# A change to a kernel

A Trainium2 kernel in Tile. Each change is traced through the code before it is run; then its result is given, and at the end why.

## The inputs

From the reference program:

~~~python
D_MODEL = 1024
BATCH = 1
SEQ = 256
DEPTH = 1
HEAD_DIM = 64
MIX_WIDTH = D_MODEL
RWKV_WIDTH = MIX_WIDTH // 2
MOBA_WIDTH = MIX_WIDTH - RWKV_WIDTH
RWKV_HEADS = RWKV_WIDTH // HEAD_DIM
MOBA_HEADS = MOBA_WIDTH // HEAD_DIM
DECAY_LORA = max(32, int(round(1.8 * D_MODEL ** 0.5 / 32)) * 32)
AAA_LORA = max(32, int(round(1.8 * D_MODEL ** 0.5 / 32)) * 32)
GATE_LORA = max(32, int(round(0.6 * D_MODEL ** 0.8 / 32)) * 32)
RWKV_LN_EPS = 64e-5
RWKV_PROJ = 3 * RWKV_WIDTH + DECAY_LORA + AAA_LORA + GATE_LORA
MOBA_PROJ = 3 * MOBA_WIDTH
IN_COLS = RWKV_PROJ + MOBA_PROJ
MOBA_BLOCK = 256
MOBA_TOPK = 3
MOBA_QUERY_CHUNK = 16
N_EXPERTS = 32
TOP_K = 4
D_FF = D_MODEL
SWIGLU_LIMIT = 7.0
SWIGLU_ALPHA = 1.702
EXPERT_ROWS = 128
NORM_EPS = 1e-6
N_MIXERS = 2
N_MEM = 256
MEM_HEADS = 4
MEM_HD = 64
SB_HEADS = 12
SB_HD = 64
SB_BLOCK = 128
HG_HEADS = 6
HG_DK = 128
HG_DV = 128
HG_CHUNK = 64
D_FF_2 = 4 * D_MODEL
D_MIX = SB_HEADS * SB_HD + MEM_HEADS * MEM_HD
LN_EPS = 1e-5
def setup_inputs(seed=0):
    out = dict(first_inputs(seed))
    for name, value in second_inputs(seed + 1).items():
        if name != "x":
            out[name + "_2"] = value
    return out
def setup_inputs(seed=0):
    import zlib
    import numpy as np
    out = dict(_drawn_inputs(seed))
    spreads = {}
    factors = {'norm1_g': 3.438,
     'rwkv_w_up': 8.0,
     'rwkv_k_k': 25.269,
     'rwkv_k_a': 3.539,
     'rwkv_ln_g': 18.589,
     'rwkv_ln_b': 45.591,
     'q_norm_g': 8.0,
     'k_norm_g': 8.0,
     'b_router': 30.878,
     'b_gate_up': 62.231,
     'b_down': 64.0,
     'ln_ffn_b_2': 2.782,
     'norm2_g': 4.894}
    for name, (base, spread) in spreads.items():
        noise = np.random.default_rng([zlib.crc32(name.encode()), seed]).standard_normal(out[name].shape)
        drawn = base * np.exp(spread * noise) if base else spread * noise
        out[name] = __import__('jax').numpy.asarray(drawn.astype(out[name].dtype))
    for name, factor in factors.items():
        out[name] = (out[name] * factor).astype(out[name].dtype)
    return out
~~~

## The kernel

This version passes the check below. Parts that the changes do not touch are left out, as marked.

~~~python
import math
from contextlib import ExitStack
import numpy as np
import concourse.bass as bass
import concourse.tile as tile
from concourse.bass import ds
from concourse import mybir
F32 = mybir.dt.float32
F32R = mybir.dt.float32r
BF16 = mybir.dt.bfloat16
I32 = mybir.dt.int32
AF = mybir.ActivationFunctionType
OP = mybir.AluOpType
AX = mybir.AxisListType
PSUM = bass.MemoryType.PSUM
T, D = 256, 1024
NE, CAP = 32, 64
# ... lines 18 to 23 stand in the diff
    n = 0
    for name, w in (("c", 8), ("g1", 8), ("g2", 8), ("mu", 15), ("w0", 4), ("a0", 4), ("kk", 4), ("ka", 4), ("rk", 4),
                    ("lng", 4), ("lnb", 4), ("g3", 8), ("b3", 8), ("qg", 1), ("kg", 1)):
        VC[name] = (n, w)
        n += w
    return n
NV = _cols()
CA = {}
CB = {}
def _consts():
# ... lines 34 to 37 left out
    a = [
        ("ident", p == f),
        ("ones", np.ones((128, 128))),
        ("lt", p < f),
        ("ngt", -1.0 * (p > f)),
        ("nones", -np.ones((128, 128))),
        ("neg", np.where(p < f, 0.0, -1e30)),
        ("iota", np.broadcast_to(f % 64, (128, 128))),
        ("sel32", p % 32 == np.arange(32)[None, :]),
# ... lines 47 to 50 left out
    b = [
# ... lines 52 to 57 left out
        ("blk16", same16),
        ("e16", p % 16 == np.arange(16)[None, :]),
# ... lines 60 to 64 left out
    for lst, col in ((a, CA), (b, CB)):
# ... lines 66 to 69 left out
        out.append(np.ascontiguousarray(np.concatenate([v.astype(np.float32) for _, v in lst], 1)))
# ... lines 71 to 74 left out
class InOrder:
    def __init__(self, tc, last=None):
        self.tc, self.last = tc, last
    def _keep(self, i):
        if self.last is not None:
# ... lines 80 to 84 left out
    def matmul(self, *a, **k):
        return self._keep(self.tc.nc.tensor.matmul(*a, **k))
    def transpose(self, *a, **k):
        return self._keep(self.tc.nc.tensor.transpose(*a, **k))
class Kernel:
    def __init__(self, tc, A, out):
        self.tc, self.nc, self.A, self.out = tc, tc.nc, A, out
        self.ne = NE
        self.es = ExitStack()
    def pool(self, name, bufs=1, side=None, es=None, **kw):
        return (es or self.es).enter_context(self.tc.tile_pool(name=name, bufs=bufs, side=side, **kw))
    def psum(self, name="ps", chain=False):
        return (self.ppr if chain else self.pps).tile([128, 512], F32, tag="ps", name=name)
    def stream(self, src, rows, cols, pool=None, pieces=1):
        t = (pool or self.ring).tile([128, 4096], F32, tag="w", name="w")
        v = t[:, :rows * cols].rearrange("p (k f) -> p k f", k=rows)
        n = rows // pieces
        for i in range(0, rows, n):
            self.last_dma = self.nc.sync.dma_start(v[:, i:i + n], src[:, i:i + n]).ins
        return v
    def split(self, pool, src, n, name, eng):
        hi = pool.tile([128, n], F32R, tag=name + "h", name=name + "h")
        lo = pool.tile([128, n], F32R, tag=name + "l", name=name + "l")
        self.nc.scalar.activation(hi, src, AF.Copy)
        eng.tensor_tensor(lo, src, hi.bitcast(F32), op=OP.subtract)
        return hi, lo
    def run(self):
        with self.es:
# ... lines 113 to 117 left out
            with ExitStack() as ep:
# ... lines 119 to 122 left out
                with self.tc.issue_after(self.last_chunk):
                    self.w3 = [self.stream(w_in[:, :, c * 512:(c + 1) * 512], 8, 512) for c in range(2)]
# ... lines 125 to 129 left out
    def setup(self):
# ... lines 131 to 146 left out
        self.gate2 = cp.tile([128, D], F32, tag="gate2", name="gate2")
# ... lines 148 to 153 left out
    def v(self, name, i=None):
        o, w = VC[name]
        return self.vec[:, o:o + w] if i is None else self.vec[:, o + i:o + i + 1]
    def k(self, name):
        o, w = CA[name]
        return self.ca[:, o:o + w]
# ... lines 160 to 164 left out
    def rsqrt(self, out, src, eps=None, scale=1.0, refine=None):
        ACT, DVE = self.nc.scalar, self.nc.vector
        w = out.shape[1]
        if eps is None:
            ACT.activation(out, src, AF.Ln, scale=scale)
        else:
            ACT.activation(out, src, AF.Ln, bias=self.eps(eps)[:out.shape[0]], scale=scale)
        ACT.activation(out, out, AF.Exp, scale=-0.5)
        if refine:
            m = refine.tile([128, 2, w], F32, tag=f"nwt{w}", name="nwt", bufs=2)
            DVE.tensor_scalar(m[:, 0], src, scale, eps, op0=OP.mult, op1=OP.add)
# ... lines 176 to 188 left out
    def expert_bias(self, pool):
        nc, A = self.nc, self.A
        ACT, DVE = nc.scalar, nc.vector
        DVE.tensor_copy(self.selb, self.k("sel32")[0:96])
# ... lines 193 to 195 left out
        for i in range(3):
            r = slice(32 * i, 32 * i + 32)
            ACT.activation(self.bgu[r], t[r], AF.Copy)
            if i < 2:
                DVE.tensor_tensor(t[32 * i + 32:32 * i + 64], t[r], self.bgu[r], op=OP.subtract)
    def phase1(self):
        nc, tc, A = self.nc, self.tc, self.A
        PE, ACT, DVE, POOL = nc.tensor, nc.scalar, nc.vector, nc.gpsimd
        ident, x1, xm, rs = self.k("ident"), self.x1, self.xm, self.rs
        right = lambda name, es, bufs=1: self.pool(name, bufs=bufs, side="right", es=es)
        e1s, e2s, e3s, eL, eA = (ExitStack() for _ in range(5))
        p1 = right("p1", e1s)
        for e in (1e-6, 64e-5, 1e-5):
            self.eps(e)
        scw = self.gate2[:, 0:512].rearrange("p (k m) -> p k m", k=8)
        POOL.memset(scw, 0.0)
        sg = p1.tile([128, 8], F32, tag="sg", name="sg")
        ACT.activation(sg, self.v("c"), AF.Sigmoid)
        DVE.tensor_tensor(scw[:, :, 32], sg, self.v("c"), op=OP.mult)
        bada = self.gate2[0:13, 512:1024]
        nc.sync.dma_start(bada[1:13], A["b_ada"])
        self.xs = ExitStack()
# ... lines 218 to 224 stand in the diff
                w = self.stream(A["w_ada"][:, i * 512:(i + 1) * 512].rearrange("(k p) f -> p k f", p=128), 8, 512)
                for k in range(8):
                    j = k % 4
                    PE.matmul(ps[32 * j:32 * j + 32, :], scw[:, k, 32 - i:64 - i], w[:, k, :],
                              start=n == 0 and 0 < k < 4, stop=n == len(cis) - 1 and k >= 4, skip_group_check=True)
# ... lines 230 to 257 stand in the diff
            for j in range(4):
                PE.matmul(ps[:, 4 * j:4 * j + 4], r[:, cols(j)], self.k("sel32")[:, i0:i0 + 4], start=True,
                          stop=True, skip_group_check=True)
# ... lines 261 to 268 stand in the diff
        self.rsqrt(rs, ss, 1e-6, 1.0 / D, p1)
        for a in range(2):
            DVE.tensor_scalar(xn[:, a], x1[:, a], rs[:, a:a + 1], None, op0=OP.mult)
        xT = []
        for k in range(8):
            if k % 2 == 0:
                ps = self.psum("xt", chain=True)
# ... lines 276 to 278 left out
            xT.append(o)
        ic = lambda t: t.rearrange("p (i j) -> p i j", j=4)
        scale1, shift1 = (p1.tile([128, 8], F32, tag=n, name=n) for n in ("scale1", "shift1"))
# ... lines 282 to 286 left out
        big = lambda n: (pe2 if n in ("gv", "rT", "vT") else pe3).tile([128, 4, T], F32, tag=n, name=n)
        X, Y = lend(0), lend(1)
        eH = ExitStack()
        ph = right("ph", eH)
        hh = ph.tile([128, 8, T], F32R, tag="hh", name="hh")
        hl = ph.tile([128, 8, T], F32R, tag="hl", name="hl")
        for g in range(2):
            pv = ada_col(ra if g == 0 else ada_rows((1, 3)), 0)
# ... lines 295 to 297 left out
            for k in range(4 * g, 4 * g + 4):
                hf = pxn.tile([128, T], F32, tag="hf", name="hf", bufs=4)
                if k % 2:
                    ACT.activation(hf, xT[k], AF.Identity, scale=scale1[:, k:k + 1], bias=shift1[:, k:k + 1])
                else:
                    DVE.tensor_scalar(hf, xT[k], scale1[:, k:k + 1], shift1[:, k:k + 1], op0=OP.mult, op1=OP.add)
                ACT.activation(hh[:, k], hf, AF.Copy)
                (POOL if k % 2 else DVE).tensor_tensor(hl[:, k], hf, hh[:, k].bitcast(F32), op=OP.subtract)
# ... lines 306 to 311 left out
        def wsplit(pool, src, ncols):
            nsp[0] += 1
            return self.split(pool, src, ncols, "ws", POOL if nsp[0] % 4 == 0 else DVE)
        def dense_T(src, ncols, tiles, consume):
            w = self.stream(src, 8, ncols)
            banks = [self.psum("pj") for _ in range((len(tiles) + 1) // 2)]
            for k in range(8):
                wh, wl = wsplit(pws, w[:, k, :], ncols)
                for i, (c0, m) in enumerate(tiles):
                    o = banks[i // 2][:m, (i % 2) * 256:(i % 2) * 256 + 256]
                    PE.matmul(o, wh[:, c0:c0 + m], hh[:, k], start=k == 0 and i % 2 == 0, stop=False,
                              skip_group_check=True)
                    PE.matmul(o, wh[:, c0:c0 + m], hl[:, k], start=False, stop=False, skip_group_check=True)
                    PE.matmul(o, wl[:, c0:c0 + m], hh[:, k], start=False, stop=k == 7, skip_group_check=True)
            for i, (c0, m) in enumerate(tiles):
                consume(i, banks[i // 2][:m, (i % 2) * 256:(i % 2) * 256 + 256], m)
        def dense_N(src, consume, then=lambda: None):
            w = self.stream(src, 8, 512)
# ... lines 330 to 341 left out
        omu = p1.tile([128, 15], F32, tag="omu", name="omu")
        DVE.tensor_scalar(omu, self.v("mu"), -1.0, 1.0, op0=OP.mult, op1=OP.add)
        pms = [pa.tile([128, T + 1], F32, tag=f"pm{i}", name=f"pm{i}") for i in range(3)]
        for t in pms:
            POOL.memset(t[:, 0:1], 0.0)
        npm = [0]
        def shift_mix(dst, ps, m, mi):
            pm = pms[npm[0] % 3]
            npm[0] += 1
            ACT.activation(pm[:m, 1:T + 1], ps, AF.Copy, scale=self.v("mu", mi)[:m])
            DVE.scalar_tensor_tensor(dst, ps, omu[:m, mi:mi + 1], pm[:m, 0:T], op0=OP.mult, op1=OP.add)
        xwa = pa.tile([128, T], F32, tag="xwa", name="xwa")
        xg = pa.tile([80, 2, T], F32, tag="xg", name="xg")
# ... lines 355 to 365 left out
        for dst, rows, col in ((sig, slice(0, 64), "w0"), (av, slice(64, 128), "a0")):
            for h in range(2):
                ps = self.psum("lo", chain=True)
                for j in range(2):
                    m = 2 * h + j
                    PE.matmul(ps[:, j * 256:(j + 1) * 256], wua[rows, m * 128:(m + 1) * 128], xwa[rows], start=True,
                              stop=True)
                    ACT.activation(dst[:, m], ps[:, j * 256:(j + 1) * 256], AF.Sigmoid, bias=self.v(col, m))
        for h in range(2):
            ps = self.psum("g", chain=True)
# ... lines 376 to 380 left out
            ACT.activation(gv[:, 2 * h:2 * h + 2].rearrange("p a b -> p (a b)"), ps, AF.Copy)
        rT, kT, vT = big("rT"), X[:, 2], big("vT")
        four = [(128 * i, 128) for i in range(4)]
        for dst, c0, mi in ((kT, 512, 4), (rT, 0, 0), (vT, 1024, 8)):
            dense_T(w_in[:, :, c0:c0 + 512], 512, four,
                    lambda i, ps, m, dst=dst, mi=mi: shift_mix(dst[:, i], ps, m, mi + i))
# ... lines 387 to 391 left out
        aT, bT, ktT, rtT, prod = sig, av, kn, G, rT
        ge = p1.tile([128, 4, 4], F32, tag="ge", name="ge")
        oka = p1.tile([128, 4], F32, tag="oka", name="oka")
# ... lines 395 to 397 left out
        for g in ((0, 2), (2, 4)):
# ... lines 399 to 402 left out
            for j, m in enumerate(ms):
                ACT.activation(sq[:, j * 256:(j + 1) * 256], kT[:, m], AF.Square, scale=self.v("kk", m))
            ps = self.psum("n2", chain=True)
# ... lines 406 to 408 left out
            for j, m in enumerate(ms):
                DVE.scalar_tensor_tensor(kn[:, m], kT[:, m], self.v("kk", m), sq[:, j * 256:(j + 1) * 256],
                                         op0=OP.mult, op1=OP.mult)
            kf = tmp("kf")
            for j, m in enumerate(ms):
                ACT.activation(kf[:, j * 256:(j + 1) * 256], av[:, m], AF.Identity, scale=self.v("ka", m),
                               bias=oka[:, m:m + 1])
            DVE.tensor_tensor(fl(kT, g), fl(kT, g), kf, op=OP.mult)
            e1, e2, e3 = tmp("e1"), tmp("e2"), tmp("e3")
            ACT.activation(e1, fl(G, g), AF.Exp, scale=-DECAY_C)
            DVE.tensor_copy(ge[:, g[0]:g[1]], e1.rearrange("p (a c t) -> p a c t", a=2, c=4)[:, :, :, 63])
            ACT.activation(e2, fl(G, g), AF.Exp, scale=DECAY_C)
            POOL.tensor_tensor(e3, fl(G, g), fl(sig, g), op=OP.subtract)
            ACT.activation(e3, e3, AF.Exp, scale=-DECAY_C)
# ... lines 423 to 425 left out
            POOL.tensor_tensor(fl(ktT, g), fl(kT, g), e2, op=OP.mult)
            POOL.tensor_tensor(fl(rtT, g), fl(rT, g), e1, op=OP.mult)
        eL.close()
        eB, eC = ExitStack(), ExitStack()
        pb = self.pool("pb", es=eB)
        blk16, e16, idd = self.kb("blk16"), self.kb("e16"), self.kb("idd")
        v4 = lambda ap: ap.rearrange("p (h q) -> p h q", h=4)
        h8 = lambda t: t.rearrange("p (h d) -> p h d", h=8)
        bc = lambda m, n: self.kb(m)[:, None, :].to_broadcast([128, n, 128])
# ... lines 435 to 437 left out
        def pairs(lhs, rhs, tt, name):
            for p in range(2):
                r = slice(64 * p, 64 * p + 64)
                ps = self.psum(name, chain=True)
                for m in range(4):
                    PE.matmul(ps[:, m * 128:(m + 1) * 128], lhs[r, m, tt], rhs[r, m, tt], start=True, stop=True,
                              skip_group_check=True)
                yield p, v4(ps)
        def sub(s):
            tt = slice(s * 128, s * 128 + 128)
            L16 = pb.tile([128, 8, 128], F32, tag="L16", name="L16")
            Lof = pb.tile([128, 8, 128], F32, tag="Lof", name="Lof", bufs=2)
# ... lines 450 to 484 stand in the diff
        DVE.tensor_scalar(qg, self.v("qg"), 0.125, None, op0=OP.mult)
        pq = right("pq", eH)
        turn = []
        def qk_norm(dst, gain):
            def f(a, ps):
                qs = pq.tile([128, 512], F32, tag="mqs", name="mqs", bufs=2)
                ACT.activation(qs, ps, AF.Copy)
# ... lines 492 to 497 left out
                DVE.tensor_tensor(h8(qs), h8(qs), r2[:, :, None].to_broadcast([128, 8, 64]), op=OP.mult)
                turn.append((dst, gain, a, qs))
            return f
        def turned():
            for dst, gain, a, qs in turn:
                pt = self.psum("mt")
                for m in range(4):
                    PE.transpose(pt[:, m * 128:(m + 1) * 128], qs[:, m * 128:(m + 1) * 128], ident)
                ACT.activation(dst[:, :, a * 128:(a + 1) * 128], pt.rearrange("p (m t) -> p m t", m=4), AF.Copy,
                               scale=gain)
            turn.clear()
        dense_N(w_in[:, :, 1824:2336], qk_norm(qn, qg))
        dense_N(w_in[:, :, 2336:2848], qk_norm(kn2, self.v("kg")), turned)
# ... lines 511 to 517 stand in the diff
        with tc.issue_after(self.last_dma):
            for c in range(4):
                r = slice(256 * c, 256 * c + 256)
                nc.sync.dma_start(wr[:, 2 * c:2 * c + 2], A["w_router"][r].rearrange("(p k) e -> p k e", k=2))
                nc.sync.dma_start(sc2[:, 2 * c:2 * c + 2], A["norm2_g"][r].rearrange("(p k) -> p k", k=2))
            nc.sync.dma_start(cvec, A["b_router"].partition_broadcast(128))
        pv = ada_col(r1, 6, by_run)
        DVE.scalar_tensor_tensor(ic(sc2), pv[:, 2:4], 1.0, ic(sc2), op0=OP.add, op1=OP.mult)
        DVE.tensor_copy(ic(sh2), pv[:, 0:2])
        ps = self.psum("cv")
        for k in range(8):
            PE.matmul(ps[:, 0:NE], sh2[:, k:k + 1].to_broadcast([128, 128]), wr[:, k], start=k == 0, stop=k == 7)
# ... lines 530 to 536 stand in the diff
            tt = slice(s * 128, s * 128 + 128)
            nat = {}
            R = (Y[:, 3] if s else kT).rearrange("p m t -> p (m t)").rearrange("p (h a j) -> p h a j", h=8, a=2)
            for n, src in (("v", vT), ("a", aT), ("b", bT), ("k", ktT)):
                if n in ("b", "k"):
                    d = pb1.tile([128, 4, 128], F32, tag="dc", name="dc")
                    for m in range(4):
                        DVE.tensor_tensor(d[:, m].rearrange("p (c t) -> p c t", c=2),
                                          src[:, m, tt].rearrange("p (c t) -> p c t", c=2),
                                          ge[:, m, 2 * s:2 * s + 2, None].to_broadcast([128, 2, 64]), op=OP.mult)
                ps = self.psum("tr", chain=True)
                for m in range(4):
                    PE.transpose(ps[:, m * 128:(m + 1) * 128], d[:, m] if n in ("b", "k") else src[:, m, tt], ident)
                if n == "a":
                    ACT.activation(R[:, :, 0, :], h8(ps), AF.Copy)
                else:
                    t = pb1.tile([128, 512], F32, tag=f"n{n}", name=f"n{n}", bufs=2 if n == "b" else 1)
                    ACT.activation(t, ps, AF.Copy)
                    nat[n] = t
            Lak, Lrk = big4("Lak"), big4("Lrk")
            Lrb = (pb1 if s else pb).tile([128, 8, 128], F32, tag="Lrb" if s else "L16", name="Lrb")
            for dst, l, r, mk in ((Lak, ktT, aT, "mak"), (Lrk, ktT, rtT, "mrk"), (Lrb, bT, rtT, "mrk")):
                for p, ps in pairs(l, r, tt, "lk"):
                    DVE.tensor_tensor(par(dst, p), ps, bc(mk, 4), op=OP.mult)
            ps = self.psum("lv", chain=True)
            for h in range(8):
                PE.matmul(ps[:, h * 64:(h + 1) * 64], Lak[:, h], nat["v"][:, h * 64:(h + 1) * 64], start=True,
                          stop=True, skip_group_check=True)
            ACT.activation(R[:, :, 1, :], h8(ps), AF.Copy)
            ps = self.psum("yv", chain=True)
            for h in range(8):
                PE.matmul(ps[half(h), (h // 2) * 128:(h // 2) * 128 + 128], nat["v"][:, h * 64:(h + 1) * 64], Lrk[:, h],
                          start=True, stop=True, skip_group_check=True)
            ACT.activation(yr[:, :, tt], v4(ps), AF.Copy)
            for c in range(2):
                if 2 * s + c > 2:
                    break
                cr = slice(64 * c, 64 * c + 64)
                ps = self.psum("zk", chain=True)
                for h in range(8):
                    hc = slice(h * 64, (h + 1) * 64)
                    PE.matmul(ps[half(h), (h // 2) * 64:(h // 2) * 64 + 64], nat["k"][cr, hc], nat["v"][cr, hc],
                              start=True, stop=True, skip_group_check=True)
                z = zs[2 * s + c] = pb1.tile([128, 256], F32, tag=f"z{2 * s + c}", name="z")
# ... lines 581 to 594 stand in the diff
            for hf in range(2):
                for dst, l, r in ((Ft, Lof, D2), (Rp, D2, R2)):
                    ps = self.psum("f", chain=True)
                    for h in range(4):
                        PE.matmul(ps[:, h * 128:(h + 1) * 128], l[:, 4 * hf + h], r[:, 4 * hf + h], start=True,
                                  stop=True, skip_group_check=True)
                    ACT.activation(dst[:, 4 * hf:4 * hf + 4], v4(ps), AF.Copy)
            U = Rp
            for it in range(3):
                Un = big4("U")
                for hf in range(2):
                    hsl = slice(4 * hf, 4 * hf + 4)
                    ps = self.psum("u", chain=True)
                    for h in range(4):
                        PE.matmul(ps[:, h * 128:(h + 1) * 128], Ft[:, 4 * hf + h], U[:, 4 * hf + h], start=True,
                                  stop=True, skip_group_check=True)
                    DVE.tensor_tensor(Un[:, hsl], v4(ps), Rp[:, hsl], op=OP.add)
# ... lines 612 to 614 left out
        py, yq = {}, []
        for s in range(2):
            parts2[s] = sub2(s)
        for s in range(2):
            nb, R, Lrb = parts2[s]
            tt = slice(s * 128, s * 128 + 128)
            U = solve(s)
            for c in range(2):
# ... lines 623 to 626 left out
                pz = self.psum("z", chain=True)
                for h in range(8):
                    hc = slice(h * 64, (h + 1) * 64)
                    PE.matmul(pz[half(h), (h // 2) * 64:(h // 2) * 64 + 64], nb[cr, hc], U[cr, h, 64:128],
                              start=h < 2, stop=False, skip_group_check=True)
                    if ch:
                        PE.matmul(pz[half(h), 256 + (h // 2) * 64:256 + (h // 2) * 64 + 64], U[cr, h, 0:64], nb[cr, hc],
                                  start=False, stop=True, skip_group_check=True)
                z = zs[ch]
                DVE.tensor_tensor(z, z, pz[:, 0:256], op=OP.add)
                if ch:
                    M = pb1.tile([128, 4, 64], F32, tag=f"M{ch}", name="M")
                    dg = pb1.tile([128, 4, 64], F32, tag="dg", name="dg")
                    POOL.tensor_tensor(dg, idd[:, None, :].to_broadcast([128, 4, 64]),
                                       ge[:, :, ch:ch + 1].to_broadcast([128, 4, 64]), op=OP.mult)
                    DVE.tensor_tensor(M, v4(pz[:, 256:512]), dg, op=OP.add)
                    pst = self.psum("state", chain=True)
                    for h in range(8):
                        PE.matmul(pst[half(h), (h // 2) * 64:(h // 2) * 64 + 64], M[half(h), h // 2],
                                  S[half(h), (h // 2) * 64:(h // 2) * 64 + 64], start=True, stop=True,
                                  skip_group_check=True)
                    DVE.tensor_tensor(z, z, pst[:, 0:256], op=OP.add)
                S = z
                yq.append((ch + 1, S))
            ps = self.psum("rp", chain=True)
            for h in range(8):
                PE.matmul(ps[half(h), (h // 2) * 128:(h // 2) * 128 + 128], U[:, h, 0:64], Lrb[:, h], start=True,
                          stop=True, skip_group_check=True)
            DVE.tensor_tensor(rtT[:, :, tt], v4(ps), rtT[:, :, tt], op=OP.add)
            py[s] = self.psum("y", chain=True)
            for h in range(8):
                PE.matmul(py[s][half(h), (h // 2) * 128:(h // 2) * 128 + 128], U[:, h, 64:128], Lrb[:, h], start=h < 2,
                          stop=False, skip_group_check=True)
            while yq and yq[0][0] // 2 == s:
                n, S_ = yq.pop(0)
                for h in range(8):
                    o = (h // 2) * 128 + (n % 2) * 64
                    PE.matmul(py[s][half(h), o:o + 64], S_[half(h), (h // 2) * 64:(h // 2) * 64 + 64],
                              rtT[half(h), h // 2, n * 64:(n + 1) * 64], start=False, stop=True, skip_group_check=True)
# ... lines 666 to 670 left out
        def moba_soft(hd):
            hp, h = hd // 2, hd % 2
            sl = slice(64 * h, 64 * h + 64)
            sc = self.psum("sc")
            PE.matmul(sc[:, 0:128], qn[sl, hp, 0:128], kn2[sl, hp, 0:128], start=True, stop=True)
            PE.matmul(sc[:, 128:384], qn[sl, hp, 128:256], kn2[sl, hp, 0:256], start=True, stop=True)
            s = sm[hd] = pmb.tile([128, 384], F32, tag="s", name="s")
            DVE.scalar_tensor_tensor(s, dist, 2.0 ** -(hd + 1), sc[:, 0:384], op0=OP.mult, op1=OP.add)
            st = pmb.tile([128, 6], F32, tag="st", name="st")
            for a, f in enumerate(parts_):
# ... lines 681 to 683 left out
            for a, f in enumerate(parts_):
                DVE.tensor_scalar(s[:, f], s[:, f], st[:, 4 + a:5 + a], None, op0=OP.mult)
        def moba_out(hd):
# ... lines 687 to 694 left out
            ACT.activation(pT, pt_[:, 0:384], AF.Copy)
# ... lines 696 to 698 left out
            if h:
                ACT.activation(ym[:, hp], po.pop(hp)[:, 0:256], AF.Copy)
# ... lines 701 to 711 left out
        self.wos = [self.stream(A["w_out"][:, c * 512:(c + 1) * 512].rearrange("(k p) f -> p k f", p=128), 8, 512)
# ... lines 713 to 716 left out
        gate = pwo.tile([128, D], F32, tag="gate", name="gate", bufs=1)
        eN = ExitStack()
        pc = right("pc", eN)
        for s in range(2):
            tt = slice(s * 128, s * 128 + 128)
            y = yr[:, :, tt]
            ps = self.psum("mean", chain=True)
# ... lines 724 to 728 left out
            ps = self.psum("var", chain=True)
            PE.matmul(ps, BM, sq, start=True, stop=True)
            self.rsqrt(sq, ps, 64e-5)
            pb_ = self.psum("bon", chain=True)
            for m in range(4):
                PE.matmul(pb_[:, m * 128:(m + 1) * 128], PB, prod[:, m, tt], start=True, stop=True,
                          skip_group_check=True)
# ... lines 736 to 744 left out
        def w_out(ks):
            todo = []
            for k in ks:
                yh, yl = self.split(pwo, ym[:, k - 4] if k > 3 else yr[:, k], T, "yo", DVE)
                for c in range(2):
                    wh, wl = wsplit(pwo, self.wos[c][:, k, :], 512)
                    todo += [(a, c, k, yh, yl, wh, wl) for a in range(2)]
                if k == 2:
                    continue
                for a, c, k, yh, yl, wh, wl in sorted(todo, key=lambda t: t[:2] if k == 3 else 0):
                    tt = slice(a * 128, (a + 1) * 128)
                    PE.matmul(po[c][a], yh[:, tt], wh, start=k == 4, stop=False)
                    PE.matmul(po[c][a], yl[:, tt], wh, start=False, stop=False)
# ... lines 758 to 766 stand in the diff
        eR = ExitStack()
        self.prp = right("pr", eR)
        for a in range(2):
            for c in range(2):
                cs = slice(c * 512, (c + 1) * 512)
                t = self.prp.tile([128, 512], F32, tag="gx", name="gx", bufs=2)
                DVE.tensor_tensor(t, po[c][a], gate[:, cs], op=OP.mult)
# ... lines 774 to 776 left out
            self.rsqrt(rs[:, a:a + 1], ss[:, a:a + 1], 1e-6, 1.0 / D, p1)
# ... lines 778 to 780 left out
        for a in range(2):
            POOL.tensor_copy(x1[:, a], xm[:, a])
# ... lines 783 to 787 left out
    def choose(self, a, wrs, cvec):
        nc = self.nc
        PE, ACT, DVE = nc.tensor, nc.scalar, nc.vector
        x1, rs, ident, pr = self.xm, self.rs, self.k("ident"), self.prp
        x1T = pr.tile([128, 8, 128], F32, tag=f"x1T{a}", name="x1T")
        for k in range(0, 8, 4):
            ps = self.psum("x1t", chain=k > 3)
# ... lines 795 to 797 left out
            if k:
                ACT.activation(x1T[:, k:k + 4], o, AF.Copy)
# ... lines 800 to 802 left out
        ps = self.psum("lg")
# ... lines 804 to 814 left out
        DVE.tensor_tensor(mask, lg, zap, op=OP.not_equal)
        self.lgs = getattr(self, "lgs", []) + [(lg, ng)]
    def rank(self):
        nc, pr, mask, W, Rm = self.nc, self.prp, self.mask, self.W, self.Rm
        PE, ACT, DVE = nc.tensor, nc.scalar, nc.vector
        for a in range(2):
            ps = self.psum("rk")
            PE.matmul(ps[:, 0:NE], self.k("lt"), mask[:, a], start=True, stop=a == 0)
            if a:
                PE.matmul(ps[:, 0:NE], self.k("ones"), mask[:, 0], start=False, stop=True)
# ... lines 825 to 827 left out
        for a, (lg, ng) in enumerate(self.lgs):
# ... lines 829 to 832 left out
    def count(self, pool):
        nc = self.nc
        ps = self.psum("ct")
        for a in range(2):
            nc.tensor.matmul(ps[:, 0:NE], self.k("ones"), self.mask[:, a], start=a == 0, stop=a == 1)
# ... lines 838 to 840 left out
        self.most = nc.values_load(self.cmax[0:1, 0:1], min_val=0, max_val=T)
    def overflow(self):
        nc, tc, A, ident = self.nc, self.tc, self.A, self.k("ident")
        PE, ACT, DVE, POOL = nc.tensor, nc.scalar, nc.vector, nc.gpsimd
        x1, xm = self.x1, self.xm
        with tc.If(self.most > CAP):
            with tc.tile_pool(name="pof", bufs=1) as pool:
# ... lines 848 to 850 left out
                with tc.For_i(0, NE, 1) as e:
# ... lines 852 to 865 left out
                    def weights(name, rows, cols):
                        w = pool.tile([128, 512], F32, tag="w", name="wo", bufs=2)
                        nc.sync.dma_start(w, A[name][ds(e, 1), rows, cols].rearrange("e p f -> p (e f)"))
                        return w
                    for a in range(2):
                        DVE.tensor_scalar(act, xm[:, a], self.rs[:, a:a + 1], None, op0=OP.mult)
                        turned(True)
                        for i in range(2):
# ... lines 874 to 888 left out
                            ACT.activation(s, g, AF.Sigmoid, scale=1.702)
# ... lines 890 to 897 left out
                        for i in range(2):
                            hs = slice(i * 512, (i + 1) * 512)
                            y = pool.tile([128, 512], F32, tag="y", name="oyy")
                            DVE.scalar_tensor_tensor(y, py[i], we[:, a:a + 1], self.gate2[:, hs], op0=OP.mult,
# ... lines 902 to 907 left out
    def issue(self, upto):
        A = self.A
        while self.issued < min(upto, 6 * self.ne):
            i = self.issued
            e, j = divmod(i, 6)
            pool = self.slot(i, lambda p: e < self.ne - 1 or p is not self.ring)
            if j < 4:
                g = A["w_gate_up"][e][256 * j:256 * (j + 1)].rearrange("(p k) f -> p k f", k=2)
                w = self.stream(g, 2, 2048, pool)
            else:
                d = A["w_down"][e][512 * (j - 4):512 * (j - 3)].rearrange("(p k) f -> p k f", k=4)
                w = self.stream(d, 4, 1024, pool, 4 if i == 6 * self.ne - 1 else 1)
# ... lines 920 to 922 left out
    def experts(self):
        nc, A = self.nc, self.A
        PE, ACT, DVE, POOL = InOrder(self.tc), nc.scalar, nc.vector, nc.gpsimd
# ... lines 926 to 931 left out
        POOL.dma_start(bd, A["b_down"])
        def bias_down():
            wt = pool.tile([32, T], F32, tag="wt", name="wt", bufs=1)
# ... lines 935 to 937 left out
            ACT.activation(wt, ps[0:32, 0:T], AF.Copy)
            DVE.tensor_tensor(bd, bd, self.gate2[0:32], op=OP.mult)
# ... lines 940 to 945 left out
        def gather(e):
# ... lines 947 to 956 left out
            for kk in range(0, 8, 4):
                ps = self.psum("ga")
                for k in range(4):
                    for a in range(2):
                        PE.matmul(ps[:, k * 128:(k + 1) * 128], xm[:, a, by_run(kk + k)], s[:, a],
                                  start=a == 0, stop=a == 1, skip_group_check=True)
                for k in range(4):
# ... lines 964 to 967 left out
                    else:
                        ACT.activation(xe[:, kk + k], o, AF.Identity, scale=g, bias=b)
# ... lines 970 to 973 left out
            swt = pool.tile([128, T], F32, tag="swt", name="swt")
            ACT.activation(swt, ps[:, 0:T], AF.Copy)
# ... lines 976 to 979 left out
        def gate_up(e, ws):
            xe = st[e & ~1][0][:, :, 64 * (e & 1):64 * (e & 1) + 64]
            pg, pu = self.psum("pg"), self.psum("pu")
            for p, off in ((pg, 0), (pu, 1024)):
                for h in range(2):
                    c = off + 512 * h
                    PE.matmul(p[64 * h:64 * h + 64, :], self.selb[:, e:e + 1].to_broadcast([96, 64]),
# ... lines 987 to 994 left out
            for c in cuts(e):
                ACT.activation(cut(s, c), cut(pg, c), AF.Sigmoid, scale=1.702)
# ... lines 997 to 1000 left out
        def down(e, act, ws):
            at = pool.tile([128, 4, 2, 64], F32, tag="at", name="at")
            for c in cuts(e):
# ... lines 1004 to 1006 left out
                ACT.activation(at[:, c], ps[:, c.start * 128:c.stop * 128].rearrange("p (j h s) -> p j h s", h=2, s=64),
                               AF.Copy)
# ... lines 1009 to 1017 left out
            for h in range(2):
                hs = slice(h * 512, (h + 1) * 512)
                DVE.tensor_tensor(st[e & ~1][2][r, hs], py[64 * h:64 * h + 64], self.gate2[64 * h:64 * h + 64, hs],
# ... lines 1021 to 1048 left out
    def memory_streams(self):
        nc, A = self.nc, self.A
        at = 6 * (self.ne - ME + 3)
        for until in (1 << 20, at - 0.5):
            self.slot(until, lambda p: p is self.ring)
# ... lines 1054 to 1057 left out
        w = self.stream(A["w_mem_kv_2"].rearrange("(k p) f -> p k f", p=128), 8, 512)
        self.mem = mem, w
    def memory_kv(self, pool):
        nc, A, ident = self.nc, self.A, self.k("ident")
        PE, ACT, DVE, POOL = nc.tensor, nc.scalar, nc.vector, nc.gpsimd
        mem, w = self.mem
        pk, pv = self.psum("mk"), [self.psum("mv") for _ in range(2)]
        for k in range(8):
# ... lines 1066 to 1068 left out
            m2 = pool.tile([128, 2 * T], F32R, tag="mhl", name="mhl", bufs=1)
            mh, ml = m2[:, 0:T], m2[:, T:2 * T]
            ACT.activation(mh, ps[:, 0:T], AF.Copy)
            DVE.tensor_tensor(ml, ps[:, 0:T], mh.bitcast(F32), op=OP.subtract)
            w2 = pool.tile([128, 1024], F32R, tag="bd", name="wml", bufs=2)
            wh, wl = w2[:, 0:512], w2[:, 512:1024]
            ACT.activation(wh, w[:, k], AF.Copy)
            (POOL if k % 2 else DVE).tensor_tensor(wl, w[:, k], wh.bitcast(F32), op=OP.subtract)
            for m in range(2):
                o = pk[:, m * 256:(m + 1) * 256]
                ws = slice(m * 128, (m + 1) * 128)
                PE.matmul(o, wh[:, ws], mh, start=k == 0 and m == 0, stop=False, skip_group_check=True)
                PE.matmul(o, wh[:, ws], ml, start=False, stop=False, skip_group_check=True)
                PE.matmul(o, wl[:, ws], mh, start=False, stop=k == 7, skip_group_check=True)
# ... lines 1083 to 1087 left out
        ACT.activation(self.kmT, pk.rearrange("p (a b) -> p a b", a=2), AF.Copy)
        for a in range(2):
            ACT.activation(self.vmm[:, a], pv[a][:, 0:256], AF.Copy)
    def phase3(self):
        nc, tc, A, ident = self.nc, self.tc, self.A, self.k("ident")
        PE, ACT, DVE, POOL = nc.tensor, nc.scalar, nc.vector, nc.gpsimd
# ... lines 1094 to 1099 left out
        def wsplit(src, n=512):
            nsp[0] += 1
            return self.split(pw, src, n, "w3", POOL if nsp[0] < 9 or nsp[0] % 4 == 0 else DVE)
        def transposed(src, gain=None, bias=None):
            xh = pc.tile([128, 8, T], F32R, tag="xh", name="xh3")
            xl = pc.tile([128, 8, T], F32R, tag="xl", name="xl3")
            for k in range(0, 8, 2):
                ps = self.psum("x3t", chain=k % 4 > 0)
# ... lines 1108 to 1123 left out
                eng = POOL if gain is not None and k % 4 else DVE
# ... lines 1125 to 1145 left out
        kT = pa.tile([128, 6, T], F32, tag="kT", name="kT3")
# ... lines 1147 to 1248 left out
        def mem_soft(hd):
            hp, h = hd // 2, hd % 2
            sl = slice(64 * h, 64 * h + 64)
            sc = self.psum("ms")
# ... lines 1253 to 1401 left out
    A = {n: nc.dram_tensor(n, v.shape, mybir.dt.from_np(v.dtype), kind="ExternalInput").ap()
         for n, v in arrays.items()}
# ... lines 1404 to 1408 left out
~~~

## The check

Each version is built for the chip and then run in the instruction-level simulator with its race detector on. The run must end, and the outputs must be finite and agree with the reference within bounds. A version can fail by a data race, a semaphore race, a deadlock, NaN or inf, wrong values, a read of memory that it has not written, or a refusal by the build. The simulator fills memory that was never written with NaN and refuses most reads of bytes that still belong to an earlier tile. Tile gives a tile its slot at its first write; tiles of one tag take their slots in the order in which the code first writes them, while other ready work may be reordered; a deadlock over slots is found when the kernel is built.

## Change 1, to the kernel above

~~~diff
--- before.py
+++ after.py
@@ -18,6 +18,7 @@
 DECAY_C = math.exp(-0.5)
 BIG = 3.0e38
 SIG_MAX = 1.0 / (1.0 + math.exp(-1.702 * 7.0))
+SB = 15
 NP, B4, NZ, ME = 4, 5, 5, 12
 VC = {}
 def _cols():
@@ -218,7 +219,7 @@
         lent = [self.pool(n, es=self.xs) for n in ("rx", "ry")]
         lend = lambda i: lent[i].tile([128, 4096], F32, tag="w", name="lent").rearrange("p (i m t) -> p i m t", i=4, m=4)
         pxn = self.pool("pxn", es=eL)
-        def ada_rows(cis):
+        def ada_rows(cis, tag="ar"):
             ps = self.psum("ada")
             PE.matmul(ps[0:32, :], ident[0:13, 1:33], bada, start=True, stop=False, skip_group_check=True)
             for n, i in enumerate(cis):
@@ -230,28 +231,12 @@
                 if i == 0:
                     nc.sync.dma_start(x1, A["x"].rearrange("(a p) d -> p a d", p=128))
                     self.expert_bias(pxn)
-            r = p1.tile([128, 512], F32, tag="ar", name="ar")
+            r = p1.tile([128, 512], F32, tag=tag, name="ar")
             ACT.activation(r, ps, AF.Copy)
             return r
-        gacc = p1.tile([128, 4, 512], F32, tag="gacc", name="gacc")
-        sc = scw[:, :, 32]
-        def gate_rows():
-            for q, i in enumerate((4, 5, 10, 11)):
-                w = self.stream(A["w_ada"][:, i * 512:(i + 1) * 512].rearrange("(k p) f -> p k f", p=128), 8, 512)
-                o, eng = gacc[:, q], POOL if q % 2 else DVE
-                for k in range(8):
-                    c = sc[:, k:k + 1]
-                    if eng is DVE and k:
-                        DVE.scalar_tensor_tensor(o, w[:, k], c, o, op0=OP.mult, op1=OP.add)
-                    else:
-                        eng.tensor_scalar(w[:, k] if k else o, w[:, k], c, None, op0=OP.mult)
-                        if k:
-                            eng.tensor_tensor(o, w[:, k], o, op=OP.add)
-                r = slice(32 * q, 32 * q + 1)
-                eng.tensor_tensor(o[r], o[r], self.gate2[r, 512:1024], op=OP.add)
-        def gate_bc(q):
+        def gate_bc(i):
             ps = self.psum("adab", chain=True)
-            PE.matmul(ps, self.k("ones"), gacc[:, q], start=True, stop=True)
+            PE.matmul(ps, self.k("sel32")[:, i:i + 1].to_broadcast([128, 128]), rg, start=True, stop=True)
             return ps
         def ada_col(r, i0, cols=lambda j: slice(j * 128, (j + 1) * 128)):
             ps = self.psum("adac")
@@ -261,8 +246,6 @@
             return ps[:, 0:16].rearrange("p (j i) -> p i j", i=4)
         xn = pxn.tile([128, 2, D], F32, tag="xn", name="xn")
         ss = p1.tile([128, 2], F32, tag="ss", name="ss")
-        for q, i in enumerate((4, 5, 10, 11)):
-            nc.gpsimd.dma_start(self.gate2[32 * q:32 * q + 1, 512:1024], A["b_ada"][i:i + 1])
         ra = ada_rows((0, 2))
         for a in range(2):
             ACT.activation(xn[:, a], x1[:, a], AF.Square, accum_out=ss[:, a:a + 1])
@@ -450,35 +433,33 @@
             for p, ps in pairs(aT, bT, tt, "lab"):
                 DVE.tensor_tensor(par(L16, p), ps, bc("m16", 4), op=OP.mult)
                 DVE.tensor_tensor(par(Lof, p), ps, bc("moff", 4), op=OP.mult)
-            Lc = pb.tile([128, 8, 16], F32, tag=f"Lc{s}", name="Lc")
             ps = self.psum("lc", chain=True)
             for h in range(8):
                 PE.matmul(ps[:, h * 16:(h + 1) * 16], L16[:, h], e16, start=True, stop=True, skip_group_check=True)
-            ACT.activation(Lc.rearrange("p h q -> p (h q)"), ps[:, 0:128], AF.Copy)
-            Tc = pb.tile([128, 8, 16], F32, tag=f"Tc{s}", name="Tc")
-            POOL.tensor_copy(Tc, e16[:, None, :].to_broadcast([128, 8, 16]))
-            return Lof, Lc, Tc
-        def invert(s, r):
-            Lof, Lc, Tc = parts[s]
-            if r % 4 == 0:
-                rows[s] = self.psum("row", chain=True)
-                for q in range(r, min(r + 4, 15)):
-                    if s == 0:
-                        sel[q] = pb.tile([128, 128], F32, tag="sel", name="sel", bufs=5)
-                        POOL.tensor_scalar(sel[q], blk16, e16[:, q:q + 1], None, op0=OP.mult)
-                    PE.matmul(rows[s][:, (q % 4) * 128:(q % 4) * 128 + 128], sel[q], Lc.rearrange("p h q -> p (h q)"),
-                              start=True, stop=True, skip_group_check=True)
+            ACT.activation(Lc[:, s].rearrange("p h q -> p (h q)"), ps[:, 0:128], AF.Copy)
+            return Lof
+        Lc, Tc = (pb.tile([128, 2, 8, 16], F32, tag=n, name=n) for n in ("Lc", "Tc"))
+        POOL.tensor_copy(Tc.rearrange("p s h q -> p (s h) q"), e16[:, None, :].to_broadcast([128, 16, 16]))
+        sel = []
+        for q in range(15):
+            sel.append(pb.tile([128, 128], F32, tag="sel", name="sel", bufs=SB))
+            POOL.tensor_scalar(sel[q], blk16, e16[:, q:q + 1], None, op0=OP.mult)
+        def invert(r):
+            if r % 2 == 0:
+                rows[0] = self.psum("row", chain=True)
+                for q in range(r, min(r + 2, 15)):
+                    PE.matmul(rows[0][:, (q % 2) * 256:(q % 2) * 256 + 256], sel[q],
+                              Lc.rearrange("p s h q -> p (s h q)"), start=True, stop=True, skip_group_check=True)
             n = 15 - r
-            t = pb.tile([128, 8, 16], F32, tag=f"tq{s}", name="tq")
-            o = (r % 4) * 128
-            DVE.tensor_tensor(t[:, :, 0:n], rows[s][:, o:o + 128].rearrange("p (h q) -> p h q", h=8)[:, :, r + 1:16],
-                              Tc[:, :, r:r + 1].to_broadcast([128, 8, n]), op=OP.mult)
-            DVE.tensor_tensor(Tc[:, :, r + 1:16], Tc[:, :, r + 1:16], t[:, :, 0:n], op=OP.add)
-        parts = [sub(s) for s in range(2)]
-        parts2, rows, sel = {}, {}, {}
+            t = pb.tile([128, 16, 16], F32, tag="tq", name="tq")
+            o = (r % 2) * 256
+            T = Tc.rearrange("p s h q -> p (s h) q")
+            DVE.tensor_tensor(t[:, :, 0:n], rows[0][:, o:o + 256].rearrange("p (h q) -> p h q", h=16)[:, :, r + 1:16],
+                              T[:, :, r:r + 1].to_broadcast([128, 16, n]), op=OP.mult)
+            DVE.tensor_tensor(T[:, :, r + 1:16], T[:, :, r + 1:16], t[:, :, 0:n], op=OP.add)
+        parts, parts2, rows = [sub(s) for s in range(2)], {}, {}
         for r in range(15):
-            for s in range(2):
-                invert(s, r)
+            invert(r)
         qn, kn2 = Y[:, 0], Y[:, 1]
         vm = Y[:, 2].rearrange("p m t -> p (m t)").rearrange("p (a f) -> p a f", a=2)
         qg = p1.tile([128, 1], F32, tag="qg", name="qg")
@@ -511,7 +492,7 @@
         dense_N(w_in[:, :, 2848:3360], lambda a, ps: ACT.activation(vm[:, a], ps, AF.Copy), turned)
         eH.close()
         r1 = ada_rows(range(6, 10))
-        gate_rows()
+        rg = ada_rows((4, 5, 10, 11), "ag")
         wr = p1.tile([128, 8, NE], F32, tag="wr", name="wr")
         cvec = self.W[:, 0]
         sc2, sh2 = self.sc2, self.sh2
@@ -530,7 +511,8 @@
         DVE.tensor_tensor(cvec, cvec, ps[:, 0:NE], op=OP.add)
         POOL.tensor_tensor(wr, wr, sc2[:, :, None].to_broadcast([128, 8, NE]), op=OP.mult)
         for m in range(4):
-            DVE.scalar_tensor_tensor(prod[:, m], rT[:, m], self.v("rk", m), kT[:, m], op0=OP.mult, op1=OP.mult)
+            ACT.activation(prod[:, m], rT[:, m], AF.Copy, scale=self.v("rk", m))
+        POOL.tensor_tensor(prod, prod, kT, op=OP.mult)
         pb1 = right("pb1", eC)
         big4 = lambda n: pb1.tile([128, 8, 128], F32, tag="b4", name=n, bufs=B4)
         def sub2(s):
@@ -581,14 +563,14 @@
                 ACT.activation(z, ps[:, 0:256], AF.Copy)
             return nat["b"], R, Lrb
         def solve(s):
-            Lof, Lc, Tc = parts[s]
+            Lof, Ts = parts[s], Tc[:, s]
             nb, R, Lrb = parts2[s]
             D2 = big4("Dt")
             Dt = D2.rearrange("p h (b q) -> p h b q", q=16)
             for hf in range(2):
                 hsl = slice(4 * hf, 4 * hf + 4)
                 (POOL if hf else DVE).tensor_tensor(
-                    Dt[:, hsl], Tc[:, hsl, None, :].to_broadcast([128, 4, 8, 16]),
+                    Dt[:, hsl], Ts[:, hsl, None, :].to_broadcast([128, 4, 8, 16]),
                     blk16.rearrange("p (b q) -> p b q", q=16)[:, None].to_broadcast([128, 4, 8, 16]), op=OP.mult)
             Ft, Rp = big4("Ft"), big4("Rp")
             R2 = R.rearrange("p h a j -> p h (a j)")
@@ -758,9 +740,9 @@
                     PE.matmul(po[c][a], yh[:, tt], wl, start=False, stop=k == 3)
                 todo = []
         w_out((4, 5, 6, 7))
-        for dst, q in ((gate, 0), (self.gate2, 2)):
+        for dst, i in ((gate, 4), (self.gate2, 10)):
             for h in range(2):
-                ACT.activation(dst[:, h * 512:(h + 1) * 512], gate_bc(q + h), AF.Copy)
+                ACT.activation(dst[:, h * 512:(h + 1) * 512], gate_bc(i + h), AF.Copy)
         eN.close()
         e2s.close()
         w_out((0, 1, 2, 3))
~~~

### Trace

1. The hunks, in order.
 - `SB = 15` is new.
 - `ada_rows` gains a `tag`, and its result tile in `p1` takes that tag.
 - `gacc`, `gate_rows` and the old `gate_bc` go. The new `gate_bc(i)` multiplies a broadcast column of `sel32` with `rg`.
 - The loop of four GpSimd DMAs into `self.gate2[32 * q:32 * q + 1, 512:1024]` goes.
 - `Lc` and `Tc` become `[128, 2, 8, 16]` tiles, `sel` gets 15 slots, and `invert(r)` handles both halves. Its PSUM row holds two 256-column products.
 - `gate_rows()` becomes `rg = ada_rows((4, 5, 10, 11), "ag")`.
 - `prod` is made by ACT and then GpSimd.
 - `solve` takes `Tc[:, s]`.
 - The gate copies use i = 4, 5, 10, 11.

2. Tag `ag`. Does `rg` displace `r1`? `r1` sits in tag `ar` and `rg` in `ag`, so the two have separate slots. `p1` is still used by later `rsqrt(..., p1)` calls, so it is open when `gate_bc` reads `rg`.

3. Indices in `ada_rows` for i = 4, 5, 10, 11. The stationary slice is `scw[:, k, 32 - i:64 - i]`: 28:60 for i=4 and 21:53 for i=11. Column 32 falls at position i, so output row 32j+i receives the k with k%4 == j. `sel32[:, i]` is one where p%32 == i, which adds rows i, 32+i, 64+i and 96+i. The bias matmul puts `bada[m+1]`, which is `b_ada[m]`, in row m. Every output partition of `gate_bc` is therefore the full gate row plus bias. The arithmetic closes, provided all operands are finite.

4. Start flags. The bias matmul opens quadrant 0 with start=True, and for n=0 the k = 1, 2, 3 matmuls open quadrants 1 to 3. The Trainium skill's PSUM page states that `first_mm` clears a bank per 32-partition quadrant, so the four do not clear each other.

5. The removed DMAs. Which bytes did they write, and does a surviving read need them? For q=0 the destination was `self.gate2[0:1, 512:1024]`; q=1, 2, 3 went to partitions 32, 64 and 96. The view `bada = self.gate2[0:13, 512:1024]` covers partitions 0 to 12. Its own load is `nc.sync.dma_start(bada[1:13], A["b_ada"])`, partitions 1 to 12 only. Partition 0, columns 512 to 1023, was therefore filled by the q=0 DMA, issued in the code before `ra = ada_rows((0, 2))`.

6. The read of that row. The first `ada_rows` issues `PE.matmul(ps[0:32, :], ident[0:13, 1:33], bada, start=True, ...)`. Its moving operand is all 13 partitions, with 512 columns each. Stationary row 0 is `ident[0, 1:33]`, all zeros. With finite data, as with `b_ada[4]` in the passing version, partition 0 contributes nothing. A zero weight does not cancel NaN: 0 times NaN is NaN.

7. Does any other printed line write partition 0 there first? `POOL.memset(scw, 0.0)` covers `gate2[:, 0:512]` only. The tile is made in `setup` with its own tag `gate2`. Lines 148 to 153 after it are left out and no write is assumed from them. The next printed writes of `gate2` are the gate copies after `w_out((4, 5, 6, 7))`, long after the first `ada_rows`. On the printed lines the row is unwritten at the read.

8. Consequence by hand. Unwritten memory holds NaN in the simulator. Each output element of `ps[0:32, :]` sums weight[0,m] * NaN, so the 32 rows become NaN in all 512 columns. Later accumulations leave NaN. `ACT.activation(r, ps, AF.Copy)` carries it to `r`, and `ada_col` sums over partitions with `sel32`, so scale and shift turn NaN in every column. This happens on every schedule, because no printed instruction fills the row before the read.

9. `invert`. For r=0, q runs over 0 and 1, columns 0:256 and 256:512 of one bank. For r=7, `o` is 256 and the row is the one made at r=6. For r=14, q=14 only, `o` = 0 and n = 1, reading column 15 of each group. `t` is `[128, 16, 16]`, matching 16 groups (s, h). `sel` has 15 tiles in 15 slots, so none is overwritten. The local name `T` hides the global only inside `invert`, where no other `T` is used. Sound.

10. `Lc` and `Tc` are made before `sub` is called, so the closure is bound. Each `sub(s)` writes `Lc[:, s]`, and `invert(0)` reads both after both calls. `Tc` is filled by one `tensor_copy` of shape `[128, 16, 16]`. `solve` reads `Tc[:, s]` as `[128, 8, 16]`, as before.

11. `prod` is `rT`. ACT scales it in place per m, then GpSimd multiplies by `kT`, shape `[128, 4, 256]` on both sides, all in SBUF. The product is the old one in another order.

12. Space. `pb` grows by 10 slots of 512 bytes for `sel`, which is 5120; `Lc`, `Tc` and `tq` total 3072 before and after. `p1` loses 8192 for `gacc` and gains 2048 for `ag`. The net is 1024 bytes less, so space does not refuse the build.

13. Weighing. The inversion, the gate product and the space all hold. The fault is the removed q=0 DMA, which had been the only printed writer of `bada` partition 0 before the first `ada_rows`, while the 13-partition matmul still reads it. The forecast is NaN in the first modulation rows, spreading from there. It is an unwritten read by cause, but it shows as NaN, since the simulator fills such memory with NaN.

Verdict before the run: it produces NaN or inf (chance of passing: 8 in 100).

### Result

The version read memory that it had not written, or went out of bounds.

~~~text
RuntimeError: Attempt to read data for sbuf tensor gate2_74 (id: 14) accessed memory that's partially uninitialized
~~~

## Trying a fix

Steps 5 to 8 found this. The message's `gate2_74` is the tile holding `bada`; "partially uninitialized" fits partition 0, columns 512 to 1023, beside 12 loaded rows. With no gate row to keep there, the bias table can start at partition 0 and drop the padding row.

~~~diff
--- before.py
+++ after.py
@@ -214,6 +214,6 @@
         ACT.activation(sg, self.v("c"), AF.Sigmoid)
         DVE.tensor_tensor(scw[:, :, 32], sg, self.v("c"), op=OP.mult)
-        bada = self.gate2[0:13, 512:1024]
-        nc.sync.dma_start(bada[1:13], A["b_ada"])
+        bada = self.gate2[0:12, 512:1024]
+        nc.sync.dma_start(bada, A["b_ada"])
         self.xs = ExitStack()
         lent = [self.pool(n, es=self.xs) for n in ("rx", "ry")]
@@ -222,5 +222,5 @@
         def ada_rows(cis, tag="ar"):
             ps = self.psum("ada")
-            PE.matmul(ps[0:32, :], ident[0:13, 1:33], bada, start=True, stop=False, skip_group_check=True)
+            PE.matmul(ps[0:32, :], ident[0:12, 0:32], bada, start=True, stop=False, skip_group_check=True)
             for n, i in enumerate(cis):
                 w = self.stream(A["w_ada"][:, i * 512:(i + 1) * 512].rearrange("(k p) f -> p k f", p=128), 8, 512)
~~~

The DMA now fills all 12 partitions that the matmul reads. Column m of `ident[0:12, 0:32]` selects `b_ada[m]` for m below 12 and gives zero above, so every output row keeps its meaning and all 32 rows are still opened. No space or slot count changes. The remaining risk is a left-out line that relies on the old row offset, or a second fault in the new inversion or gate path. Chance of passing: 88 in 100.

The patched version passed the check.

The run confirms that no read of unwritten bytes remains and that the outputs agree with the reference; the patched version was not run on a chip. The patch cures the fault: the matmul now reads just the 12 loaded rows. It gives up no part of the change and adds no order. "Steps 5 to 8 found this" is too wide, since step 8 predicts NaN sums and the run stopped at the read.

## Why change 1 failed

The deciding rule comes from the check: a matmul's read may not cover bytes that were never written, whatever weight they would be given. The zeros of `ident[0, 1:33]` therefore do not excuse the read. Before the change, the q=0 trip of `nc.gpsimd.dma_start(self.gate2[32 * q:32 * q + 1, 512:1024], ...)` filled the row while it loaded bias for the old gate rows.

On a chip, finite leftovers would be multiplied by zero and do no harm, while a leftover NaN or inf would spoil the sums. Which of the two the row would hold is open; not run.

The trace in hindsight. The cause was found, but the manner of failure was forecast wrongly: NaN was expected in the outputs, while the run stopped at the read. Steps 5 and 6 decided it, tying the removed q=0 transfer to row 0 of `bada`.

Step 8, "the 32 rows become NaN", and step 13, "it shows as NaN", are false for this run: the simulator refused the read, so no such sum was reached. Step 7, "The next printed writes of `gate2` are the gate copies", is false: the write to `scw[:, :, 32]` and the load of `bada[1:13]` come earlier, though neither touches that row. Step 11, "The product is the old one in another order", is also false: both versions multiply `rT` by `rk` first and then by `kT`, now in two instructions on other engines.

Step 7 left lines 148 to 153 open; the message settles that nothing had filled every byte read. The patched version settles that steps 9 to 12 hide no fault the check sees.

To carry over. When a change deletes a load into part of a shared tile, list every surviving read that covers those bytes, including matmul rows whose weight is zero, and find who writes them now. An unwritten operand row can stop the run at the read itself, before any NaN appears.
